# Transformer layer with top-k attention, pooling and a grouped mixture of experts

A Trainium2 kernel in raw Bass, and a series of changes to it. Each change is traced through the code, then its result is given.

The kernel projects 512 tokens, runs attention and pooled mixing, normalises the rows, routes each token to experts and ends with a second layer norm. The 32 experts run as 16 pairs: the GPSIMD queue gathers rows of `h_dram` into `xe`, and the tensor engine transposes them (`rows`), multiplies them (`gate_up`), transposes the activations and multiplies again (`down`). The scalar and vector engines share the moves out of the PSUM banks. The sync queue refills three pairs of weight slots, and the first 14 pairs are stored to `y_dram` while the last two are placed by matmuls with `placeT`. Each engine has its own instruction stream, and counts on named semaphores order the engines and the reuse of buffers and banks.

## The inputs

The reference program's inputs, by name, type and shape:

~~~text
x: float32 [1, 512, 1024]
w_in: float32 [1, 1024, 2632]
w_pool: float32 [1, 4, 128, 128]
pool_scale: float32 [1, 512]
w_out: float32 [1, 1024, 1024]
rel_bias: float32 [32, 8]
ln1_g: float32 [1, 1024]
ln1_b: float32 [1, 1024]
w_r1: float32 [1, 1024, 4]
b_r1: float32 [1, 4]
w_r2: float32 [1, 1024, 32]
b_r2: float32 [1, 32]
w_gate: float32 [1, 32, 1024, 256]
w_up: float32 [1, 32, 1024, 256]
w_down: float32 [1, 32, 256, 1024]
ln2_g: float32 [1, 1024]
ln2_b: float32 [1, 1024]
~~~

## The kernel

This version passes the check below. Parts that the changes do not touch are left out, as marked.

~~~python
import math
from contextlib import ExitStack
import numpy as np
import concourse.bass as bass
from concourse import mybir
F32 = mybir.dt.float32
F32R = mybir.dt.float32r
BF16 = mybir.dt.bfloat16
U32 = mybir.dt.uint32
I32 = mybir.dt.int32
ALU = mybir.AluOpType
ACT = mybir.ActivationFunctionType
AX = mybir.AxisListType
P = 128
SEQ = 512
D = 1024
NT = SEQ // P
KD = D // P
HEADS = 8
HD = 64
AW = HEADS * HD
NA = AW // P
TOPK = min(256, SEQ // 4)
WINDOWS = (2, 4, 8, 16)
PAD = WINDOWS[-1]
BUCKETS = 32
MAX_DIST = 128
Q_OFF, K_OFF, V_OFF, IQ_OFF = 0, AW, 2 * AW, 3 * AW
IK_OFF = IQ_OFF + AW
IW_OFF = IK_OFF + HD
U_OFF = IW_OFF + HEADS
GROUPS = 4
PER_GROUP = 8
NE = GROUPS * PER_GROUP
DE = 256
ME = DE // P
CAP = 64
SLOTS = 6
PAIRS = NE // 2
LAST = PAIRS - 1
KEPT = 2
STORED = PAIRS - KEPT
PAIR_SLOTS = ((2, 3), (1, 0), (4, 5))
EPS = 1e-5
ALPHA = 2.0 ** 0.25
BIG = 1e30
UNUSED = 4096
NONCAUSAL = -1e38
TAKEN = -3e38
TW = SEQ + P
SCALE = HD ** -0.5
def bucket_onehot():
# ... lines 53 to 58 left out
def head_counts():
    t = np.arange(PAD) + 1
    return np.stack([w / np.minimum(t, w) for w in WINDOWS]).astype(np.float32)
def layer_kernel(nc, x, w_in, w_pool, pool_scale, w_out, rel_bias, ln1_g, ln1_b, w_r1, b_r1, w_r2, b_r2,
                 w_gate, w_up, w_down, ln2_g, ln2_b, onehot, headfix, out):
    ctx = ExitStack()
    with ctx:
        base = [(nc.sbuf_base + 63) // 64 * 64]
        KB = 1024
        T_LAG, PV_LAG = 4, 5
        LG = 7
        QKB = 4
        def at(name, offset, shape, dt=F32):
            return nc.alloc_sbuf_tensor_at(name, [P, *shape], dt, offset=base[0] + offset)
        SLOT = 3 * KD * DE * 4
# ... lines 74 to 95 left out
        RB = KD * AW * 4
# ... lines 97 to 112 left out
        OSLOT = 4
# ... lines 114 to 119 left out
        mix_high = at("mix_high", o, [KD, SEQ], F32R)
        xe = [at(f"xe{i}", o + 4 * KB * i, [D]) for i in range(2)]
        xeT = [at(f"xeT{i}", o + 8 * KB + 4 * KB * i, [KD, P]) for i in range(2)]
        o += 16 * KB
        wt_high = [at(f"wt_high{i}", o + 4 * KB * i, [KD, P], F32R) for i in range(2)]
        ptmp = [at(f"ptmp{i}", o + 2176 * i, [PAD + SEQ]) for i in range(2)]
        lg += [at(f"lg{3 + i}", o + 2 * KB * i, [SEQ]) for i in range(4)]
        hT = [at(f"hT{i}", o + 4 * KB * i, [KD, P]) for i in range(2)]
        ye = [at(f"ye{i}", o + 4 * KB * i, [D]) for i in range(2)]
        place_w = at("place_w", o + 4 * KB, [KEPT, NT, 2, CAP])
        o += 8 * KB
        ikT = at("ikT", o, [SEQ])
        score = at("score", o + 2 * KB, [SEQ])
        relu = [at(f"relu{i}", o + 4 * KB + 2 * KB * i, [SEQ]) for i in range(4)]
        bm = [at(f"bm{i}", o + 4 * KB + 2 * KB * i, [SEQ]) for i in range(4)]
        x_again = [[at("x_again0_0", o, [D // 2]), at("x_again0_1", o + 2 * KB, [D // 2])],
                   [at("x_again1_0", o + 4 * KB, [D // 2]), at("x_again1_1", o + 10 * KB, [D // 2])]]
        placeT = at("placeT", o, [KEPT, NT, P])
        sil = [at(f"sil{i}", o + 4 * KB + KB * i, [DE]) for i in range(2)]
        act_row = [at(f"act_row{i}", o + 6 * KB + KB * i, [DE]) for i in range(2)]
        actT = [at(f"actT{i}", o + 8 * KB + KB * i, [ME, P]) for i in range(2)]
        hot_tok = at("hot_tok", o + 6 * KB, [NT, 2, NE])
        hot_rank = at("hot_rank", o + 7 * KB, [NT, 2, NE])
        at_rank = at("at_rank", o + 8 * KB, [NT, 2, CAP])
        iwT = at("iwT", o + 10 * KB, [SEQ])
        o += 12 * KB
        cursor = [o]
        def small(name, shape, dt=F32):
            n = int(np.prod(shape)) * (2 if dt == BF16 else 4)
            t = at(name, cursor[0], shape, dt)
            cursor[0] += (n + 31) // 32 * 32
            return t
        ident = small("ident", [P])
        tri = small("tri", [P])
        ones = small("ones", [P])
# ... lines 155 to 167 left out
        rinv = small("rinv", [8])
        probe = small("probe", [1])
        stats = small("stats", [2, 6])
        mv = small("mv", [2])
# ... lines 172 to 213 left out
        bank = [ctx.enter_context(nc.psum_tensor(f"bank{i}", [P, 512], F32)) for i in range(8)]
        y_dram = nc.dram_tensor("y_rows", (2 * SEQ, D), F32, kind="Internal").ap()
        h_dram = nc.dram_tensor("h_rows", (SEQ, D), F32, kind="Internal").ap()
        row_dram = nc.dram_tensor("bias_rows", (P, HEADS, TW), F32, kind="Internal")
        def sem(name):
            return ctx.enter_context(nc.semaphore(name))
# ... lines 220 to 281 left out
        placeT_ps = sem("placeT_ps")
        placeT_ready = sem("placeT_ready")
        last_ps = sem("last_ps")
        mean_ready = sem("mean_ready")
        std2_ready = sem("std2_ready")
        h_ready = sem("h_ready")
        out_ready = sem("out_ready")
        hT_ps = sem("hT_ps")
# ... lines 290 to 312 left out
        xeT_dve = sem("xeT_dve")
        gu_ps = sem("gu_ps")
        silu_ready = sem("silu_ready")
        act_ready = sem("act_ready")
        actT_ps = sem("actT_ps")
        actT_ready = sem("actT_ready")
        y_ps = sem("y_ps")
        y_lo = sem("y_lo")
        y_hi = sem("y_hi")
        y_stored = [sem(f"y_stored{i}") for i in range(2)]
        y_gathered = [sem(f"y_gathered{t}") for t in range(NT)]
        out_stored = sem("out_stored")
        count_ps = sem("count_ps")
        count_ready = sem("count_ready")
        o_rowsT_ps = sem("o_rowsT_ps")
        o_rowsT_ready = sem("o_rowsT_ready")
        o_w_in = sem("o_w_in")
        o_gu_ps = sem("o_gu_ps")
        o_silu_ready = sem("o_silu_ready")
        o_act_ready = sem("o_act_ready")
        o_weight_ready = sem("o_weight_ready")
        o_y_ps = sem("o_y_ps")
        o_added = sem("o_added")
        o_chain = sem("o_chain")
        group_cols = [IQ_OFF, Q_OFF, K_OFF, U_OFF, V_OFF]
        IQ, Q, K, U, V = range(5)
# ... lines 339 to 342 left out
        LATE = len(tiles) - 2
# ... lines 344 to 353 left out
        NU = len(units)
        def keys(b):
            return P * (b + 1)
        def half_rows(n):
            return slice(CAP * n, CAP * n + CAP)
        def tile_parts(i):
            kind, m = tiles[i]
# ... lines 361 to 365 left out
        FIRST_SPLIT = 16
        mixes = [8, 10, 12, 14]
        def split_of_wo(u):
            c = u // 2 - FIRST_SPLIT // 2
            return None if u % 2 or not 0 <= c < KD else (c // 2, slice(D // 2 * (c % 2), D // 2 * (c % 2) + D // 2))
        def qk_bank(u):
            return u % 2 if u < 20 else u % QKB
        EARLY_ROUNDS = 4
        FIRST_V = tile_no[(V, 0)]
        def half(hh):
            return slice(HD * (hh % 2), HD * (hh % 2) + HD)
        SMALLS = 8 + NA
        LAST_BANKS = ((0, 1), (2, 6), (3, 7), (4, 5))
        block = ctx.enter_context(nc.Block())
        @block.sync
        def _(sp):
# ... lines 382 to 414 left out
            def load_gate_up(e, j, loaded):
                for s, src in enumerate((w_gate, w_up)):
                    sp.dma_start(wgu[j][:, s, :, :], src[0, bass.ds(e, 1), :, :].rearrange("o (p k) f -> p (o k) f", p=P)).then_inc(loaded, 16)
            def load_down(e, j, loaded):
                sp.dma_start(wd[j][:, :, :], w_down[0, bass.ds(e, 1), :, :].rearrange("o (p m) n -> p (o m) n", p=P)).then_inc(loaded, 16)
            def load_expert(e):
                j = PAIR_SLOTS[e // 2 % 3][e % 2]
                load_gate_up(e, j, gu_in_slot[j])
                load_down(e, j, down_in_slot[j])
# ... lines 424 to 427 left out
            def load_x_again(t):
                for i in range(2):
                    sp.dma_start(x_again[t % 2][i][:, :], xv[t][:, D // 2 * i:D // 2 * (i + 1)]).then_inc(x_again_in[t % 2], 16)
            load_x_again(0)
            load_x_again(1)
            for e in (0, 1, 2):
                load_expert(e)
            def store_h(t):
                sp.wait_ge(h_ready, t + 1)
                sp.dma_start(h_dram[P * t:P * t + P, :], h[:, t, :]).then_inc(h_stored, 16)
            for t in range(2):
                sp.wait_ge(res_ready, t + 1)
                load_x_again(t + 2)
                store_h(t)
            sp.wait_ge(out_ps, NT)
            load_expert(3)
            store_h(2)
            load_gate_up(4, PAIR_SLOTS[2][0], gu_in_slot[PAIR_SLOTS[2][0]])
            store_h(3)
            load_down(4, PAIR_SLOTS[2][0], down_in_slot[PAIR_SLOTS[2][0]])
            sp.wait_ge(gathered[0], 16)
            load_expert(5)
            def next_gate_up(p):
                sp.wait_ge(gu_ps, p + 1)
                for n in range(2):
                    j = PAIR_SLOTS[p % 3][n]
                    load_gate_up(2 * (p + 3) + n, j, gu_in_slot[j])
            def next_down(p):
                sp.wait_ge(y_ps, 2 * p + 2)
                for n in range(2):
                    j = PAIR_SLOTS[p % 3][n]
                    load_down(2 * (p + 3) + n, j, down_in_slot[j])
            next_gate_up(0)
            for p in range(PAIRS - 4):
                next_down(p)
                next_gate_up(p + 1)
            next_down(PAIRS - 4)
            sp.wait_ge(y_ps, 2 * (LAST - 1))
            sp.dma_start(g2[:, :], ln2_g[0].partition_broadcast(P)).then_inc(ln2_in, 16)
            sp.dma_start(b2[:, :], ln2_b[0].partition_broadcast(P)).then_inc(ln2_in, 16)
            for i in range(2):
                sp.wait_ge(y_stored[i], 16 * (STORED // 2))
            for t in range(NT):
                for c in range(2):
                    sp.dma_start(yg[t][c][:, :], y_dram[SEQ * c + P * t:SEQ * c + P * t + P, :]).then_inc(y_gathered[t], 16)
            sp.wait_ge(y_ps, 2 * LAST)
            sp.wait_ge(count_ready, 1)
            with sp.If(sp.value_load(mosti[0:1, 0:1], min_val=0, max_val=SEQ) > CAP):
                with sp.Fori(0, NE) as e:
                    sp.wait_ge(o_y_ps, e * NT + 1)
                    load_gate_up(e, OSLOT, o_w_in)
# ... lines 479 to 485 left out
        def _(pool):
            n = [0]
            def link(ins):
                n[0] += 1
                ins.then_inc(pool_chain, 1)
                pool.wait_ge(pool_chain, n[0])
            link(pool.memset(ident[:, :], 0.0))
            link(pool.affine_select(out=ident[:, :], in_=ident[:, :], compare_op=ALU.not_equal, fill=1.0, base=0,
                                    pattern=[[-1, P]], channel_multiplier=1))
            pool.memset(ones[:, :], 1.0).then_inc(consts_ready, 1)
# ... lines 496 to 500 left out
            link(pool.memset(earlier[:, 0, :], 0.0))
            for t, pat, b0, cm in ((iota_e, [[1, NE]], 0, 0), (iota_r, [[1, CAP]], 1, 0)):
                link(pool.iota(t[:, :], pattern=pat, base=b0, channel_multiplier=cm, allow_small_or_imprecise_dtypes=True))
            link(pool.iota(gid[:, :, :], pattern=[[1, GROUPS], [0, PER_GROUP]], base=0, channel_multiplier=0,
# ... lines 505 to 507 left out
            pool.memset(zero[:, :], 0.0).then_inc(zero_ready, 1)
            pool.memset(eps_t[:, :], EPS / ALPHA ** 2).then_inc(zero_ready, 1)
            def tile_low(i):
                if i < FIRST_V:
                    raw, high, low = tile_parts(i)
                    pool.wait_ge(wt_high_ready, i + 1)
                    pool.tensor_tensor(low, raw, high.bitcast(F32), ALU.subtract).then_inc(wt_low_ready, 1)
# ... lines 515 to 575 left out
            for t in range(NT):
                pool.wait_ge(norm_ready, t + 1)
                pool.wait_ge(hT_ps, t + 1)
                link(pool.tensor_tensor(h[:, t, :], h[:, t, :], g1[:, :], ALU.mult))
                pool.tensor_tensor(h[:, t, :], h[:, t, :], b1[:, :], ALU.add).then_inc(h_ready, 1)
            pool.wait_ge(out_ps, NT)
            for i in range(2):
# ... lines 583 to 586 left out
            def gather(p):
                i = p % 2
                if p >= 2:
                    pool.wait_ge(xeT_ps, 2 * (p - 2) + 2)
                pool.indirect_dma_start(out=xe[i][:, :], out_offset=None, in_=h_dram,
                                        in_offset=bass.IndirectOffsetOnAxis(ap=row_from[:, p:p + 1], axis=0),
                                        bounds_check=SEQ - 1, oob_is_err=False).then_inc(gathered[i], 16)
            def store_y(p):
                pool.wait_ge(y_lo, p + 1)
                pool.wait_ge(y_hi, p + 1)
                pool.indirect_dma_start(out=y_dram, out_offset=bass.IndirectOffsetOnAxis(ap=row_to[:, p:p + 1], axis=0),
                                        in_=ye[p % 2][:, :], in_offset=None,
                                        bounds_check=2 * SEQ - 1, oob_is_err=False).then_inc(y_stored[p % 2], 16)
            for p in range(3):
                gather(p)
            pool.wait_ge(row_to_ready, 1)
            pool.wait_ge(y_zeroed, 16)
            for p in range(STORED):
                if p + 3 < PAIRS:
                    gather(p + 3)
                store_y(p)
        @block.scalar
        def _(act):
            act.dma_start(relb[0:BUCKETS, :], rel_bias).then_inc(onehot_in, 16)
            act.dma_start(hot_c[0:BUCKETS, :], onehot).then_inc(onehot_in, 16)
            def tile_high(i):
                if i < FIRST_V:
                    kind, m = tiles[i]
                    raw, high, low = tile_parts(i)
                    if kind == "ik":
                        act.wait_ge(wik_in, 16)
                    elif m == 0:
                        act.wait_ge(group_in[ring_of[kind]], 16 * (kind // 3 + 1))
                    act.activation(high, raw, ACT.Copy).then_inc(wt_high_ready, 1)
            tile_high(0)
            for g in range(2 * NT):
                act.wait_ge(xT_ps, g + 1)
                k0 = 4 * (g % 2)
                act.activation(xT_high[:, k0:k0 + 4, P * (g // 2):P * (g // 2) + P], bank[g % 2][:, :].rearrange("p (k t) -> p k t", k=4),
                               ACT.Copy).then_inc(xT_high_ready, 1)
            tile_high(1)
            for item in front:
                if item[0] == "tile":
# ... lines 630 to 632 left out
                    if kind == "ik":
                        act.activation(ikT[0:HD, :], bank[2][0:HD, :], ACT.Copy)
                        act.activation(ikT[HD:P, :], bank[2][0:HD, :], ACT.Copy)
                        act.activation(iwT[0:HEADS, :], bank[2][HD:HD + HEADS, :], ACT.Copy).then_inc(proj_sb, 1)
                        tile_high(2)
                        continue
                    dst = {IQ: iqT[:, m, :], Q: qT[:, m, :], K: kT[:, m, :],
                           U: uT[:, m, PAD:], V: v_sb[:, m, :]}[kind]
                    act.activation(dst, bank[2 + i % 2][:, :], ACT.Copy).then_inc(proj_sb, 1)
                    tile_high(i + 2)
                    if (kind, m) == (V, 1):
                        act.wait_ge(wo_in[1], 16)
                        act.wait_ge(row_out, 16)
                        for k in range(KD // 2, KD - 2):
                            act.activation(wo_high[k][:, :], wo[1][:, k - KD // 2, :], ACT.Copy).then_inc(wo_high_ready, 1)
                    if (kind, m) == (K, NA - 1):
                        act.wait_ge(group_in[ring_of[V]], 32)
                        for c in range(4):
                            act.activation(v_high[:, 2 * c:2 * c + 2, :], ring[ring_of[V]][:, 2 * c:2 * c + 2, :], ACT.Copy).then_inc(v_high_ready, 1)
                elif item[0] == "score":
                    _, b, j = item
# ... lines 654 to 658 left out
            for u in range(NU + PV_LAG):
                if 0 <= u - T_LAG < NU:
# ... lines 661 to 663 left out
                    if w >= 2:
                        act.wait_ge(pv_ps, w - 1)
                    act.activation(pT[w % 2][:, 0:keys(b)], bank[4 + w % 2][:, 0:keys(b)], ACT.Copy).then_inc(pT_ready, 1)
                if u < NU:
                    b, hh = units[u]
# ... lines 669 to 674 left out
                if u >= PV_LAG and units[u - PV_LAG][1] == HEADS - 1:
                    b = units[u - PV_LAG][0]
                    act.wait_ge(pv_ps, u - PV_LAG + 1)
                    act.activation(mix_high[:, 0:NA, P * b:P * b + P], bank[6 + b % 2][:, :].rearrange("p (m t) -> p m t", m=NA),
                                   ACT.Copy).then_inc(attn_high, 1)
                if u in (4, 8):
                    i = LATE + u // 4 - 1
                    act.wait_ge(proj_ps, i + 1)
                    act.activation(v_sb[:, tiles[i][1], :], bank[2 + i % 2][:, :], ACT.Copy).then_inc(proj_sb, 1)
                if u - 1 in mixes:
                    g = mixes.index(u - 1)
                    act.wait_ge(mixed_ps, g + 1)
                    act.activation(mix_high[:, NA + g, :], bank[3 - g % 2][:, :], ACT.Copy, scale=pscale[:, g:g + 1]).then_inc(mixed_high, 1)
                if u in (9, 11):
                    k = KD - 2 + (u - 9) // 2
                    act.activation(wo_high[k][:, :], wo[1][:, k - KD // 2, :], ACT.Copy).then_inc(wo_high_ready, 1)
                if split_of_wo(u):
                    k, cols = split_of_wo(u)
                    act.wait_ge(wo_in[0], 16)
                    act.activation(wo_high[k][:, cols], wo[0][:, k, cols], ACT.Copy).then_inc(wo_high_ready, 1)
            def normalise(t, k, rows):
                act.wait_ge(var_ready, k + 1)
                act.activation(std[:, :], var_e[:, :], ACT.Sqrt).then_inc(std_ready, 1)
                act.wait_ge(scale_ready, k + 1)
                act.activation(rows, rows, ACT.Identity, bias=nmr[:, 0:1], scale=rstd[:, 0:1]).then_inc(norm_ready, 1)
            def transposed_h(t):
                act.wait_ge(hT_ps, t + 1)
                if t >= 2:
                    act.wait_ge(router_ps, t - 1)
                for k in range(KD // 2):
                    ins = act.activation(hT[t % 2][:, k, :], bank[4][:, P * k:P * k + P], ACT.Identity,
                                         bias=bT[:, k:k + 1], scale=gT[:, k:k + 1])
                ins.then_inc(hT_ready, 1)
# ... lines 708 to 712 left out
            def rows_out(p):
                i = p % 2
                act.wait_ge(xeT_ps, 2 * p + 1)
                if p >= 2:
                    act.wait_ge(gu_ps, p - 1)
                act.activation(xeT[i][:, 0:4, :], bank[0][:, :].rearrange("p (k t) -> p k t", k=4), ACT.Copy).then_inc(xeT_act, 1)
            def silu(p):
                i = p % 2
                act.wait_ge(gu_ps, p + 1)
                if p >= 2:
                    act.wait_ge(act_ready, p - 1)
                act.activation(sil[i][:, :], bank[2 + i][:, 0:DE], ACT.Silu).then_inc(silu_ready, 1)
            def act_out(p):
                i = p % 2
                act.wait_ge(actT_ps, p + 1)
                if p >= 2:
                    act.wait_ge(y_ps, 2 * (p - 2) + 2)
                act.activation(actT[i][:, :, :], bank[6 + i][:, 0:ME * P].rearrange("p (m t) -> p m t", m=ME), ACT.Copy).then_inc(actT_ready, 1)
            def y_out(p):
                act.wait_ge(y_ps, 2 * p + 2)
                if p >= 2:
                    act.wait_ge(y_stored[p % 2], 16 * (p // 2))
                act.activation(ye[p % 2][:, 512:], bank[5][:, :], ACT.Copy).then_inc(y_hi, 1)
            for t in range(NT):
                act.wait_ge(top_ready, t + 1)
                act.activation(ex[:, t, :], gl[:, t, 0:GROUPS], ACT.Exp, bias=neg[:, t, 0:1], accum_out=zs[:, t, 0:1])
                act.activation(zs[:, t, 1:2], em8[:, t, 1:2], ACT.Exp, bias=neg[:, t, 1:2]).then_inc(gate_exp, 1)
            act.activation(probe[:, :], ones[:, 0:1], ACT.Silu)
            act.wait_ge(h_stored, 16 * NT)
            act.wait_ge(hT_ps, NT)
            rows_out(0)
            rows_out(1)
            silu(0)
            act_out(0)
            for q in range(KEPT):
                act.wait_ge(placeT_ps, q + 1)
                act.activation(placeT[:, q, :, :], bank[4 + q][:, :].rearrange("p (t s) -> p t s", t=NT), ACT.Copy).then_inc(placeT_ready, 1)
            for p in range(LAST - 1):
                rows_out(p + 2)
                y_out(p)
                silu(p + 1)
                act_out(p + 1)
            y_out(LAST - 1)
            act.wait_ge(count_ready, 1)
            with act.If(act.value_load(mosti[0:1, 0:1], min_val=0, max_val=SEQ) > CAP):
                for t in range(NT):
                    for k in range(2):
                        act.wait_ge(o_rowsT_ps, 2 * t + k + 1)
                        act.activation(o_rowsT[:, 4 * k:4 * k + 4, P * t:P * t + P], bank[k][:, :].rearrange("p (k t) -> p k t", k=4),
                                       ACT.Copy).then_inc(o_rowsT_ready, 1)
                with act.Fori(0, NE) as e:
                    act.wait_ge(o_gu_ps, e + 1)
                    act.wait_ge(o_act_ready, e + 1)
                    for m in range(ME):
                        act.activation(o_sil[:, m, :], bank[m][:, :], ACT.Silu).then_inc(o_silu_ready, 1)
            silu(LAST)
            act_out(LAST)
            y_out(LAST)
            for t in range(NT):
                act.wait_ge(mean_ready, t + 1)
                act.activation(square[:, :], h[:, t, :], ACT.Square, bias=neg_mean[:, t:t + 1], accum_out=square_sum[:, t:t + 1]).then_inc(act_chain, 1)
                act.wait_ge(act_chain, t + 1)
                act.activation(std2[:, t:t + 1], square_sum[:, t:t + 1], ACT.Sqrt, bias=eps_t[:, 0:1], scale=1.0 / D).then_inc(std2_ready, 1)
        @block.vector
        def _(dve):
            n = [0]
            def link(ins):
                n[0] += 1
                ins.then_inc(dve_chain, 1)
                dve.wait_ge(dve_chain, n[0])
# ... lines 783 to 793 left out
            def topk_round(b):
                s_b = score[:, 0:keys(b)]
                link(dve.max(m8[:, :], s_b))
                link(dve.match_replace(out=s_b, in_to_replace=m8[:, :], in_values=s_b, imm_value=TAKEN))
            def mark_kept(b):
                link(dve.tensor_scalar(keep[b][:, :], score[:, 0:keys(b)], TAKEN / 2, -BIG, ALU.is_gt, ALU.mult))
                dve.sem_inc(keep_ready, 1)
# ... lines 801 to 823 left out
            def wo_second_half_low(k):
                dve.wait_ge(wo_high_ready, k - KD // 2 + 1)
                dve.tensor_tensor(wo_low[1][:, k - KD // 2, :], wo[1][:, k - KD // 2, :], wo_high[k][:, :].bitcast(F32),
                                  ALU.subtract).then_inc(wo_low_dve, 1)
# ... lines 828 to 875 left out
            def statistics(k, rows):
                for i in range(2):
                    link(dve.bn_stats(stats[:, i, :], rows[:, 512 * i:512 * i + 512]))
                link(dve.bn_aggr(mv[:, :], stats[:, :, :]))
                dve.tensor_scalar(var_e[:, :], mv[:, 1:2], EPS, None, ALU.add).then_inc(var_ready, 1)
            def factors(k):
                if k >= 1:
                    dve.wait_ge(norm_ready, k)
                dve.wait_ge(std_ready, k + 1)
                link(dve.reciprocal(rstd[:, :], std[:, :]))
                dve.tensor_scalar(nmr[:, :], mv[:, 0:1], rstd[:, 0:1], -1.0, ALU.mult, ALU.mult).then_inc(scale_ready, 1)
            def transposed_h(t):
                dve.wait_ge(hT_ps, t + 1)
                if t >= 2:
                    dve.wait_ge(router_ps, t - 1)
                for k in range(KD // 2, KD):
                    ins = dve.tensor_scalar(hT[t % 2][:, k, :], bank[5][:, P * (k - KD // 2):P * (k - KD // 2) + P],
                                            gT[:, k:k + 1], bT[:, k:k + 1], ALU.mult, ALU.add)
                ins.then_inc(hT_ready_dve, 1)
            def route(t):
                dve.wait_ge(router_ps, t + 1)
                ps = bank[6 + t % 2][:, 0:GROUPS + NE]
                link(dve.tensor_tensor(gl[:, t, 0:GROUPS], ps[:, 0:GROUPS], br[:, 0:GROUPS], ALU.add))
                dve.tensor_tensor(lf[:, :], ps[:, GROUPS:], br[:, GROUPS:], ALU.add).then_inc(router_sb, 1)
                dve.wait_ge(router_sb, t + 1)
                link(dve.max(gm8[:, :], gl[:, t, :]))
                link(dve.max_index(gi8[:, :], gm8[:, :], gl[:, t, :]))
                link(dve.tensor_copy(gidx[:, :], gi8[:, 0:1]))
                link(dve.tensor_scalar(pen[:, :], gid[:, :, :].rearrange("p g e -> p (g e)"), gidx[:, 0:1], -BIG, ALU.not_equal, ALU.mult))
                link(dve.tensor_tensor(lf[:, :], lf[:, :], pen[:, :], ALU.add))
                link(dve.max(em8[:, t, :], lf[:, :]))
                link(dve.max_index(ei8[:, :], em8[:, t, :], lf[:, :]))
                link(dve.tensor_copy(eidx[:, t, :], ei8[:, 0:2]))
                link(dve.tensor_tensor(hot[:, t, :, :], iota_e[:, :].unsqueeze(1).to_broadcast([P, 2, NE]),
                                       eidx[:, t, :].unsqueeze(2).to_broadcast([P, 2, NE]), ALU.is_equal))
                link(dve.tensor_tensor(hsum[:, t, :], hot[:, t, 0, :], hot[:, t, 1, :], ALU.add))
                dve.sem_inc(hot_ready, 1)
                dve.tensor_tensor(earlier[:, t + 1, :], hsum[:, t, :], earlier[:, t, :], ALU.add).then_inc(earlier_ready, 1)
                dve.wait_ge(earlier_ready, t + 1)
                dve.tensor_tensor(hot_tok[:, t, :, :], hot[:, t, :, :], tok[:, t, :].unsqueeze(2).to_broadcast([P, 2, NE]),
                                  ALU.mult).then_inc(hot_tok_ready, 1)
                link(dve.tensor_scalar(neg[:, t, 0:1], gm8[:, 0:1], -1.0, None, ALU.mult))
                link(dve.tensor_scalar(neg[:, t, 1:2], em8[:, t, 0:1], -1.0, None, ALU.mult))
                dve.sem_inc(top_ready, 1)
# ... lines 920 to 935 left out
            def place(t0, t1, ps):
                ranks_ps = ps.rearrange("p (t e) -> p t e", e=NE)
                for c in range(2):
                    ins = dve.scalar_tensor_tensor(out=hot_rank[:, t0:t1, c, :], in0=ranks_ps, scalar=1.0, in1=hot[:, t0:t1, c, :],
                                                   op0=ALU.add, op1=ALU.mult)
                link(ins)
                link(dve.tensor_reduce(out=rk[:, t0:t1, :], in_=hot_rank[:, t0:t1, :, :], axis=AX.X, op=ALU.add))
                for t in range(t0, t1):
                    ins = dve.tensor_tensor(at_rank[:, t, :, :], iota_r[:, :].unsqueeze(1).to_broadcast([P, 2, CAP]),
                                            rk[:, t, :].unsqueeze(2).to_broadcast([P, 2, CAP]), ALU.is_equal)
                link(ins)
                dve.sem_inc(at_rank_ready, 1)
                dve.tensor_tensor(rank1[:, t0:t1, :], hot_rank[:, t0:t1, 0, :], hot_rank[:, t0:t1, 1, :], ALU.add).then_inc(rank1_ready, 1)
            dve.wait_ge(rank_ps, 1)
            place(0, NT - 1, bank[3][:, 0:NE * (NT - 1)])
            transposed_h(NT - 1)
            route(NT - 1)
            dve.wait_ge(rank_ps, 2)
            place(NT - 1, NT, bank[0][:, 0:NE])
            dve.wait_ge(list_ps, 1)
            link(dve.tensor_scalar(lstf[:, :], bank[2][:, 0:PAIRS], float(UNUSED), None, ALU.add))
            link(dve.tensor_scalar(lsth[:, :], lstf[:, :], float(SEQ), -float(SEQ), ALU.is_ge, ALU.mult))
            dve.tensor_tensor(row_from[:, :], lstf[:, :], lsth[:, :], ALU.add).then_inc(list_ready, 1)
            dve.tensor_copy(row_to[:, :], lstf[:, :]).then_inc(row_to_ready, 1)
            def gated(p):
                i = p % 2
                dve.wait_ge(silu_ready, p + 1)
                if p >= 2:
                    dve.wait_ge(actT_ps, p - 1)
                dve.tensor_tensor(act_row[i][:, :], bank[2 + i][:, DE:2 * DE], sil[i][:, :], ALU.mult).then_inc(act_ready, 1)
            def y_out(p):
                dve.wait_ge(y_ps, 2 * p + 1)
                if p >= 2:
                    dve.wait_ge(y_stored[p % 2], 16 * (p // 2))
                dve.tensor_copy(ye[p % 2][:, 0:512], bank[4][:, :]).then_inc(y_lo, 1)
            def rows_out(p):
                i = p % 2
                dve.wait_ge(xeT_ps, 2 * p + 2)
                if p >= 2:
                    dve.wait_ge(gu_ps, p - 1)
                dve.tensor_copy(xeT[i][:, 4:8, :], bank[1][:, :].rearrange("p (k t) -> p k t", k=4)).then_inc(xeT_dve, 1)
            rows_out(0)
            rows_out(1)
# ... lines 979 to 983 left out
            link(dve.tensor_tensor(wt[:, :, 0], wt[:, :, 0], zs[:, :, 0], ALU.mult))
            link(dve.reciprocal(wt[:, :, 0], wt[:, :, 0]))
            link(dve.tensor_tensor(wt[:, :, 1], wt[:, :, 0], zs[:, :, 1], ALU.mult))
            for c in range(2):
                link(dve.tensor_tensor(last_rank[:, c, :, :], hot[:, :, c, 2 * STORED:NE], rk[:, :, c:c + 1].to_broadcast([P, NT, 2 * KEPT]), ALU.mult))
                link(dve.tensor_tensor(last_wt[:, c, :, :], hot[:, :, c, 2 * STORED:NE], wt[:, :, c:c + 1].to_broadcast([P, NT, 2 * KEPT]), ALU.mult))
            link(dve.tensor_tensor(last_rank[:, 0, :, :], last_rank[:, 0, :, :], last_rank[:, 1, :, :], ALU.add))
            link(dve.tensor_tensor(last_wt[:, 0, :, :], last_wt[:, 0, :, :], last_wt[:, 1, :, :], ALU.add))
            gated(0)
            for q in range(KEPT):
                for t in range(NT):
                    for e in range(2):
                        ins = dve.tensor_scalar(place_w[:, q, t, e, :], iota_r[:, :], last_rank[:, 0, t, 2 * q + e:2 * q + e + 1],
                                                last_wt[:, 0, t, 2 * q + e:2 * q + e + 1], ALU.is_equal, ALU.mult)
                ins.then_inc(place_ready, 1)
            for p in range(LAST - 1):
                rows_out(p + 2)
                y_out(p)
                gated(p + 1)
            y_out(LAST - 1)
            with dve.If(dve.value_load(mosti[0:1, 0:1], min_val=0, max_val=SEQ) > CAP):
                dve.wait_ge(rank1_ready, 2)
                for t in range(NT):
                    dve.tensor_scalar(scr[:, :], hot[:, t, 0, :], wt[:, t, 0:1], None, ALU.mult).then_inc(o_chain, 1)
                    dve.wait_ge(o_chain, 3 * t + 1)
                    dve.scalar_tensor_tensor(out=scr[:, :], in0=hot[:, t, 1, :], scalar=wt[:, t, 1:2], in1=scr[:, :],
                                             op0=ALU.mult, op1=ALU.add).then_inc(o_chain, 1)
                    dve.wait_ge(o_chain, 3 * t + 2)
                    dve.scalar_tensor_tensor(out=over[:, t, :], in0=rank1[:, t, :], scalar=float(CAP), in1=scr[:, :],
                                             op0=ALU.is_gt, op1=ALU.mult).then_inc(o_chain, 1)
                    dve.wait_ge(o_chain, 3 * t + 3)
                dve.sem_inc(o_added, 1)
                dve.sem_inc(o_act_ready, 1)
                with dve.Fori(0, NE) as e:
                    dve.wait_ge(o_added, e * NT + 1)
                    dve.tensor_copy(over_e[:, :], over[:, :, bass.ds(e, 1)].rearrange("p t o -> p (t o)")).then_inc(o_weight_ready, 1)
                    dve.wait_ge(o_silu_ready, e * ME + ME)
# ... lines 1021 to 1025 left out
                    for t in range(NT):
                        dve.wait_ge(o_y_ps, e * NT + t + 2)
                        for c in range(2):
                            hv = h[:, t, 512 * c:512 * c + 512]
                            ins = dve.scalar_tensor_tensor(out=hv, in0=bank[4 + 2 * (t % 2) + c][:, :], scalar=over_e[:, t:t + 1], in1=hv,
                                                           op0=ALU.mult, op1=ALU.add)
                        ins.then_inc(o_added, 1)
            def add_stored(t):
                dve.wait_ge(y_gathered[t], 32)
                for c in range(2):
                    link(dve.scalar_tensor_tensor(out=h[:, t, :], in0=yg[t][c][:, :], scalar=wt[:, t, c:c + 1], in1=h[:, t, :],
                                                  op0=ALU.mult, op1=ALU.add))
# ... lines 1038 to 1047 left out
            def finish(t):
                dve.wait_ge(std2_ready, t + 1)
                link(dve.reciprocal(rstd2[:, t:t + 1], std2[:, t:t + 1]))
                dve.scalar_tensor_tensor(out=yg[t][1][:, :], in0=yg[t][0][:, :], scalar=rstd2[:, t:t + 1], in1=b2[:, :],
                                         op0=ALU.mult, op1=ALU.add).then_inc(out_ready, 1)
# ... lines 1053 to 1065 left out
        def _(pe):
# ... lines 1067 to 1211 left out
            def ranks(t0, t1, out):
                pe.wait_ge(hot_ready, t1)
                pe.matmul(out, tri[:, :], hsum[:, t0:t1, :], start=True, stop=False)
                return pe.matmul(out, ones[:, :], earlier[:, t0:t1, :], start=False, stop=True)
# ... lines 1216 to 1236 left out
            def rows(p):
                i = p % 2
                pe.wait_ge(gathered[i], 16 * (p // 2) + 16)
                if p:
                    pe.wait_ge(xeT_act, p)
                    pe.wait_ge(xeT_dve, p)
                xv = xe[i][:, :].rearrange("t (p k) -> t k p", k=KD)
                for k in range(KD):
                    ins = pe.transpose(bank[k // 4][:, P * (k % 4):P * (k % 4) + P], xv[:, k, :], ident[:, :])
                    if k % 4 == 3:
                        ins.then_inc(xeT_ps, 1)
            def gate_up(p):
                i = p % 2
                slots = PAIR_SLOTS[p % 3]
                pe.wait_ge(xeT_act, p + 1)
                pe.wait_ge(xeT_dve, p + 1)
                for j in slots:
                    pe.wait_ge(gu_in_slot[j], 32 * (p // 3) + 32)
                for k in range(KD):
                    for n in range(2):
                        ins = pe.matmul(bank[2 + i][half_rows(n), :], xeT[i][:, k, half_rows(n)], wgu[slots[n]][:, :, k, :], start=k == 0, stop=k == KD - 1)
                ins.then_inc(gu_ps, 1)
            def transpose_act(p):
                i = p % 2
                pe.wait_ge(act_ready, p + 1)
                if p >= 2:
                    pe.wait_ge(actT_ready, p - 1)
                av = act_row[i][:, :].rearrange("t (p m) -> t m p", m=ME)
                for m in range(ME):
                    ins = pe.transpose(bank[6 + i][:, P * m:P * m + P], av[:, m, :], ident[:, :])
                ins.then_inc(actT_ps, 1)
            def down(p):
                i = p % 2
                for j in PAIR_SLOTS[p % 3]:
                    pe.wait_ge(down_in_slot[j], 16 * (p // 3) + 16)
                pe.wait_ge(actT_ready, p + 1)
                for c in range(2):
                    if p:
                        pe.wait_ge((y_lo, y_hi)[c], p)
                    for m in range(ME):
                        for n in range(2):
                            ins = pe.matmul(bank[4 + c][half_rows(n), :], actT[i][:, m, half_rows(n)], wd[PAIR_SLOTS[p % 3][n]][:, m, 512 * c:512 * c + 512],
                                            start=m == 0, stop=m == ME - 1)
                    ins.then_inc(y_ps, 1)
            rows(0)
            gate_up(0)
            rows(1)
            transpose_act(0)
            for q in range(KEPT):
                pe.wait_ge(place_ready, q + 1)
                for t in range(NT):
                    ins = pe.transpose(bank[4 + q][:, P * t:P * t + P], place_w[:, q, t, :, :].rearrange("p n s -> p (n s)"), ident[:, :])
                ins.then_inc(placeT_ps, 1)
            pe.wait_ge(placeT_ready, KEPT)
            for p in range(LAST - 1):
                rows(p + 2)
                down(p)
                gate_up(p + 1)
                transpose_act(p + 1)
            down(LAST - 1)
            pe.wait_ge(count_ready, 1)
            with pe.If(pe.value_load(mosti[0:1, 0:1], min_val=0, max_val=SEQ) > CAP):
                pe.wait_ge(y_lo, LAST)
                pe.wait_ge(y_hi, LAST)
                pe.wait_ge(xeT_act, PAIRS)
                pe.wait_ge(xeT_dve, PAIRS)
                for t in range(NT):
                    for k in range(2):
                        if t:
                            pe.wait_ge(o_rowsT_ready, 2 * t + k - 1)
                        for q in range(4):
                            ins = pe.transpose(bank[k][:, P * q:P * q + P], h[:, t, :].rearrange("p (c k) -> p k c", k=KD)[:, 4 * k + q, :], ident[:, :])
                        ins.then_inc(o_rowsT_ps, 1)
                pe.wait_ge(o_rowsT_ready, 2 * NT)
                pe.sem_inc(o_y_ps, 1)
                with pe.Fori(0, NE) as e:
                    pe.wait_ge(o_w_in, e * 48 + 48)
                    pe.wait_ge(o_act_ready, e + 1)
                    pe.wait_ge(o_added, e * NT + 1)
                    for s in range(2):
                        for m in range(ME):
# ... lines 1318 to 1320 left out
                    pe.wait_ge(o_act_ready, e + 2)
                    for t in range(NT):
                        if t >= 2:
                            pe.wait_ge(o_added, e * NT + t)
                        for c in range(2):
                            for m in range(ME):
                                ins = pe.matmul(bank[4 + 2 * (t % 2) + c][:, :], o_act[:, m, P * t:P * t + P], wd[OSLOT][:, m, 512 * c:512 * c + 512],
                                                start=m == 0, stop=m == ME - 1)
                        ins.then_inc(o_y_ps, 1)
                pe.wait_ge(o_added, NE * NT + 1)
            def place_rows(t, p):
                for c in range(2):
                    pe.wait_ge((y_lo, y_hi)[c], p + 1)
                    ins = pe.matmul(bank[LAST_BANKS[t][c]][:, :], placeT[:, p - STORED, t, :], ye[p % 2][:, 512 * c:512 * c + 512],
                                    start=p == STORED, stop=p == LAST)
                    if p == LAST:
                        ins.then_inc(last_ps, 1)
            pe.wait_ge(xeT_act, PAIRS)
            pe.wait_ge(xeT_dve, PAIRS)
            for t in range(2):
                place_rows(t, STORED)
            gate_up(LAST)
            transpose_act(LAST)
            down(LAST)
            for t in range(2):
                place_rows(t, LAST)
            for t in range(2, NT):
                place_rows(t, STORED)
                place_rows(t, LAST)
_INS = ['x', 'w_in', 'w_pool', 'pool_scale', 'w_out', 'rel_bias', 'ln1_g', 'ln1_b', 'w_r1', 'b_r1', 'w_r2', 'b_r2',
        'w_gate', 'w_up', 'w_down', 'ln2_g', 'ln2_b']
def kernel(**inputs):
# ... lines 1353 to 1355 left out
    from concourse.bass_utils import run_bass_kernel_spmd as _run
    nc = _bacc.Bacc("TRN2", target_bir_lowering=False, num_devices=1)
    arrays, args = {}, []
    given = {name: inputs[name] for name in _INS}
    given["onehot"] = bucket_onehot()
    given["headfix"] = head_counts()
    for name, a in given.items():
        a = _np.ascontiguousarray(a)
        arrays[f"in_{name}_dram"] = a
        args.append(nc.dram_tensor(f"in_{name}_dram", a.shape, _mybir.dt.from_np(a.dtype), kind="ExternalInput").ap())
    args.append(nc.dram_tensor("out_0_dram", (1, SEQ, D), _mybir.dt.float32, kind="ExternalOutput").ap())
# ... lines 1367 to 1370 left out
~~~

## The check

Each version is built for the chip and then run in the instruction-level simulator with its race detector on. The run must end, and the outputs must be finite and agree with the reference within bounds. A version can fail by a data race (a PSUM bank conflict among them), a semaphore race, a deadlock, NaN or inf, wrong values, a read of memory that it has not written, or a refusal by the build. The simulator fills memory that was never written with NaN and refuses most reads of bytes that still belong to an earlier tile.

## Change 1, to the kernel above

This one passes the check and is taken as given; a later change starts from it.

~~~diff
--- before.py
+++ after.py
@@ -40,6 +40,7 @@
 LAST = PAIRS - 1
 KEPT = 2
 STORED = PAIRS - KEPT
+PLACE = 4
 PAIR_SLOTS = ((2, 3), (1, 0), (4, 5))
 EPS = 1e-5
 ALPHA = 2.0 ** 0.25
@@ -126,7 +127,6 @@
         lg += [at(f"lg{3 + i}", o + 2 * KB * i, [SEQ]) for i in range(4)]
         hT = [at(f"hT{i}", o + 4 * KB * i, [KD, P]) for i in range(2)]
         ye = [at(f"ye{i}", o + 4 * KB * i, [D]) for i in range(2)]
-        place_w = at("place_w", o + 4 * KB, [KEPT, NT, 2, CAP])
         o += 8 * KB
         ikT = at("ikT", o, [SEQ])
         score = at("score", o + 2 * KB, [SEQ])
@@ -135,6 +135,7 @@
         x_again = [[at("x_again0_0", o, [D // 2]), at("x_again0_1", o + 2 * KB, [D // 2])],
                    [at("x_again1_0", o + 4 * KB, [D // 2]), at("x_again1_1", o + 10 * KB, [D // 2])]]
         placeT = at("placeT", o, [KEPT, NT, P])
+        place_w = at("place_w", o + 10 * KB, [NT, 2, CAP])
         sil = [at(f"sil{i}", o + 4 * KB + KB * i, [DE]) for i in range(2)]
         act_row = [at(f"act_row{i}", o + 6 * KB + KB * i, [DE]) for i in range(2)]
         actT = [at(f"actT{i}", o + 8 * KB + KB * i, [ME, P]) for i in range(2)]
@@ -744,14 +745,14 @@
             rows_out(1)
             silu(0)
             act_out(0)
-            for q in range(KEPT):
-                act.wait_ge(placeT_ps, q + 1)
-                act.activation(placeT[:, q, :, :], bank[4 + q][:, :].rearrange("p (t s) -> p t s", t=NT), ACT.Copy).then_inc(placeT_ready, 1)
             for p in range(LAST - 1):
                 rows_out(p + 2)
+                silu(p + 1)
                 y_out(p)
-                silu(p + 1)
                 act_out(p + 1)
+                if 0 <= p - PLACE < KEPT:
+                    act.wait_ge(placeT_ps, p - PLACE + 1)
+                    act.activation(placeT[:, p - PLACE, :, :], bank[6 + p % 2][:, :].rearrange("p (t s) -> p t s", t=NT), ACT.Copy).then_inc(placeT_ready, 1)
             y_out(LAST - 1)
             act.wait_ge(count_ready, 1)
             with act.If(act.value_load(mosti[0:1, 0:1], min_val=0, max_val=SEQ) > CAP):
@@ -768,6 +769,7 @@
             silu(LAST)
             act_out(LAST)
             y_out(LAST)
+            act.activation(probe[:, :], eps_t[:, :], ACT.Sqrt)
             for t in range(NT):
                 act.wait_ge(mean_ready, t + 1)
                 act.activation(square[:, :], h[:, t, :], ACT.Square, bias=neg_mean[:, t:t + 1], accum_out=square_sum[:, t:t + 1]).then_inc(act_chain, 1)
@@ -946,9 +948,9 @@
                 link(ins)
                 dve.sem_inc(at_rank_ready, 1)
                 dve.tensor_tensor(rank1[:, t0:t1, :], hot_rank[:, t0:t1, 0, :], hot_rank[:, t0:t1, 1, :], ALU.add).then_inc(rank1_ready, 1)
+            transposed_h(NT - 1)
             dve.wait_ge(rank_ps, 1)
             place(0, NT - 1, bank[3][:, 0:NE * (NT - 1)])
-            transposed_h(NT - 1)
             route(NT - 1)
             dve.wait_ge(rank_ps, 2)
             place(NT - 1, NT, bank[0][:, 0:NE])
@@ -990,16 +992,19 @@
             link(dve.tensor_tensor(last_rank[:, 0, :, :], last_rank[:, 0, :, :], last_rank[:, 1, :, :], ALU.add))
             link(dve.tensor_tensor(last_wt[:, 0, :, :], last_wt[:, 0, :, :], last_wt[:, 1, :, :], ALU.add))
             gated(0)
-            for q in range(KEPT):
-                for t in range(NT):
-                    for e in range(2):
-                        ins = dve.tensor_scalar(place_w[:, q, t, e, :], iota_r[:, :], last_rank[:, 0, t, 2 * q + e:2 * q + e + 1],
-                                                last_wt[:, 0, t, 2 * q + e:2 * q + e + 1], ALU.is_equal, ALU.mult)
-                ins.then_inc(place_ready, 1)
             for p in range(LAST - 1):
+                if 0 <= p - PLACE < KEPT:
+                    q = p - PLACE
+                    if q:
+                        dve.wait_ge(placeT_ps, q)
+                    for t in range(NT):
+                        for e in range(2):
+                            ins = dve.tensor_scalar(place_w[:, t, e, :], iota_r[:, :], last_rank[:, 0, t, 2 * q + e:2 * q + e + 1],
+                                                    last_wt[:, 0, t, 2 * q + e:2 * q + e + 1], ALU.is_equal, ALU.mult)
+                    ins.then_inc(place_ready, 1)
                 rows_out(p + 2)
+                gated(p + 1)
                 y_out(p)
-                gated(p + 1)
             y_out(LAST - 1)
             with dve.If(dve.value_load(mosti[0:1, 0:1], min_val=0, max_val=SEQ) > CAP):
                 dve.wait_ge(rank1_ready, 2)
@@ -1282,16 +1287,17 @@
             gate_up(0)
             rows(1)
             transpose_act(0)
-            for q in range(KEPT):
-                pe.wait_ge(place_ready, q + 1)
-                for t in range(NT):
-                    ins = pe.transpose(bank[4 + q][:, P * t:P * t + P], place_w[:, q, t, :, :].rearrange("p n s -> p (n s)"), ident[:, :])
-                ins.then_inc(placeT_ps, 1)
-            pe.wait_ge(placeT_ready, KEPT)
             for p in range(LAST - 1):
                 rows(p + 2)
+                gate_up(p + 1)
                 down(p)
-                gate_up(p + 1)
+                if 0 <= p - PLACE < KEPT:
+                    pe.wait_ge(place_ready, p - PLACE + 1)
+                    for t in range(NT):
+                        ins = pe.transpose(bank[6 + p % 2][:, P * t:P * t + P], place_w[:, t, :, :].rearrange("p n s -> p (n s)"), ident[:, :])
+                    ins.then_inc(placeT_ps, 1)
+                if 0 <= p - PLACE - 1 < KEPT:
+                    pe.wait_ge(placeT_ready, p - PLACE)
                 transpose_act(p + 1)
             down(LAST - 1)
             pe.wait_ge(count_ready, 1)
~~~

## Change 2, on top of change 1

~~~diff
--- before.py
+++ after.py
@@ -460,8 +460,10 @@
                     load_down(2 * (p + 3) + n, j, down_in_slot[j])
             next_gate_up(0)
             for p in range(PAIRS - 4):
+                if p + 1 < PAIRS - 4:
+                    next_gate_up(p + 1)
                 next_down(p)
-                next_gate_up(p + 1)
+            next_gate_up(PAIRS - 4)
             next_down(PAIRS - 4)
             sp.wait_ge(y_ps, 2 * (LAST - 1))
             sp.dma_start(g2[:, :], ln2_g[0].partition_broadcast(P)).then_inc(ln2_in, 16)
~~~

On the sync queue, each `next_gate_up(p + 1)` except the last is now issued before `next_down(p)` rather than after it. Two things are to be checked: whether each `gu_ps` wait is reached without needing a `wd` load queued behind it, and whether each `wgu` and `wd` slot is refilled only after the matmuls of the pair that last used it.

In step p, `next_gate_up(p + 1)` waits for `gu_ps` at p + 2. On the tensor engine `gate_up(p + 1)` stands before `down(p)`, so the last user of `wd` ahead of it is `down(p - 1)`. At p = 5 the wait for 7 needs `wd` of pair 4, loaded by `next_down(1)`, and `wgu` of pair 6, loaded by `next_gate_up(3)`. Both precede it in the queue, and pairs 0 to 2 were loaded before the loop. `next_down(5)` needs `down(5)`, whose `wd` came from `next_down(2)`. No wait needs a load behind it, and the calls still cover 0 to 12 once each.

`next_gate_up(p)` refills `PAIR_SLOTS[p % 3]` after `gu_ps` reaches p + 1, raised by the last of the 16 matmuls of `gate_up(p)`. The Trainium skill's page "TensorE: Matmul & The Clock Gate" says matmuls complete in program order, so all 16 have read the slots. `next_down(p)` waits for `y_ps` at 2p + 2, both column halves of `down(p)`. Each refill carries its own guard, whichever call is issued first.

Verdict: it passes the check.

Result: the version passed the check.

## Change 3, on top of change 2

~~~diff
--- before.py
+++ after.py
@@ -747,14 +747,14 @@
             rows_out(1)
             silu(0)
             act_out(0)
+            for q in range(KEPT):
+                act.wait_ge(placeT_ps, q + 1)
+                act.activation(placeT[:, q, :, :], bank[4 + q][:, :].rearrange("p (t s) -> p t s", t=NT), ACT.Copy).then_inc(placeT_ready, 1)
             for p in range(LAST - 1):
                 rows_out(p + 2)
+                y_out(p)
                 silu(p + 1)
-                y_out(p)
                 act_out(p + 1)
-                if 0 <= p - PLACE < KEPT:
-                    act.wait_ge(placeT_ps, p - PLACE + 1)
-                    act.activation(placeT[:, p - PLACE, :, :], bank[6 + p % 2][:, :].rearrange("p (t s) -> p t s", t=NT), ACT.Copy).then_inc(placeT_ready, 1)
             y_out(LAST - 1)
             act.wait_ge(count_ready, 1)
             with act.If(act.value_load(mosti[0:1, 0:1], min_val=0, max_val=SEQ) > CAP):
~~~

On the scalar engine, the `placeT` copies move ahead of the pair loop and read `bank[4 + q]`, and `y_out(p)` again precedes `silu(p + 1)`. Two things are to be checked: whether `placeT_ps` can reach `q + 1` before the scalar engine enters its pair loop, and whether `bank[4 + q]` holds the transposed `place_w` when it is copied.

Ahead of its pair loop the scalar engine now has `rows_out(0)`, `rows_out(1)`, `silu(0)`, `act_out(0)` and a wait for `placeT_ps` at 1. The tensor engine raises that count under `if 0 <= p - PLACE < KEPT:`, first at p = 4, so it must finish steps 0 to 3 beforehand. In step 0, `rows(2)` and `gate_up(1)` need `xeT_act` at 2, and `down(0)` needs `actT_ready` at 1; both are supplied before the wait.

Then `transpose_act(1)` needs `act_ready` at 2. `gated(0)` gave 1, and `gated(1)` needs `silu_ready` at 2. `silu(0)` gave 1, and `silu(1)` lies in the scalar loop, behind the wait for `placeT_ps`, which is 0. The tensor engine waits for the vector engine, that for the scalar engine, and that for the tensor engine.

The transposes go to `bank[6 + p % 2]`, banks 6 and 7, while banks 4 and 5 take the output of `down`. Copying `bank[4 + q]` would put expert outputs into `placeT`. This second fault is never reached, because both copies stand behind the wait that is never met.

Verdict: it deadlocks.

Result: the version deadlocked.

~~~text
DeadlockException: Deadlock detected!
simulate(): machine quiescent with 13 timeline(s) still parked — deadlock:
  Core 0: PE waits for DVE, DVE waits for ACT, ACT waits for PE.
  The program has branches, so an instruction said to be still to come may never run.
  Core 0: PE is stuck at I-4128 (Matmult, kernel.py:1273): act_ready (Sem214) is 1 and must be >= 2. DVE I-2427 (TensorTensor, kernel.py:969) would add 1, but DVE is stuck at it; 14 more instructions would add to it.
  Core 0: DVE is stuck at I-2427 (TensorTensor, kernel.py:969): silu_ready (Sem213) is 1 and must be >= 2. ACT I-1340 (Activation, kernel.py:727) would add 1, but comes 5 instructions after I-1331, where ACT is stuck; 14 more instructions would add to it.
[cut]
~~~

## Change 4, on top of change 2

~~~diff
--- before.py
+++ after.py
@@ -127,6 +127,7 @@
         lg += [at(f"lg{3 + i}", o + 2 * KB * i, [SEQ]) for i in range(4)]
         hT = [at(f"hT{i}", o + 4 * KB * i, [KD, P]) for i in range(2)]
         ye = [at(f"ye{i}", o + 4 * KB * i, [D]) for i in range(2)]
+        place_w = at("place_w", o + 4 * KB, [KEPT, NT, 2, CAP])
         o += 8 * KB
         ikT = at("ikT", o, [SEQ])
         score = at("score", o + 2 * KB, [SEQ])
@@ -747,14 +748,14 @@
             rows_out(1)
             silu(0)
             act_out(0)
+            for q in range(KEPT):
+                act.wait_ge(placeT_ps, q + 1)
+                act.activation(placeT[:, q, :, :], bank[4 + q][:, :].rearrange("p (t s) -> p t s", t=NT), ACT.Copy).then_inc(placeT_ready, 1)
             for p in range(LAST - 1):
                 rows_out(p + 2)
+                y_out(p)
                 silu(p + 1)
-                y_out(p)
                 act_out(p + 1)
-                if 0 <= p - PLACE < KEPT:
-                    act.wait_ge(placeT_ps, p - PLACE + 1)
-                    act.activation(placeT[:, p - PLACE, :, :], bank[6 + p % 2][:, :].rearrange("p (t s) -> p t s", t=NT), ACT.Copy).then_inc(placeT_ready, 1)
             y_out(LAST - 1)
             act.wait_ge(count_ready, 1)
             with act.If(act.value_load(mosti[0:1, 0:1], min_val=0, max_val=SEQ) > CAP):
~~~

An earlier allocation named `place_w` is added over part of the `ye` region, and the scalar engine copies `placeT` from `bank[4 + q]` before its pair loop, with `y_out(p)` before `silu(p + 1)`. Two things are to be checked: whether both `place_w` allocations are accepted and the intended one is used, and whether `placeT_ps` can reach `q + 1` before that loop begins.

The added tensor is 2 × 4 × 2 × 64 × 4 = 4096 bytes at `o + 4 * KB`, exactly the bytes of `ye[1]`. `at` places tensors by `offset`, and overlays such as `hT` and `ye` at one `o` are normal here. The Python name `place_w` is bound again, after `o += 8 * KB`, to the `[NT, 2, CAP]` tensor at `o + 10 * KB`. `place_w[:, t, e, :]` and `place_w[:, t, :, :]` address that one, so no instruction uses the earlier tensor and `ye[1]` is undisturbed.

Before its loop the scalar engine now waits for `placeT_ps` at 1, with `silu` issued once. The tensor engine first raises `placeT_ps` in step p = 4. In step 0 it gets through `down(0)` and meets `transpose_act(1)`, which needs `act_ready` at 2 and finds 1. `gated(1)` would supply it but needs `silu_ready` at 2, also 1. `silu(1)` is in the scalar loop, behind the wait. The three engines wait in a ring.

The copies also name `bank[4 + q]`, while the transposes fill banks 6 and 7. That second fault stays behind the unmet wait.

Verdict: it deadlocks.

Result: the version deadlocked.

~~~text
DeadlockException: Deadlock detected!
simulate(): machine quiescent with 13 timeline(s) still parked — deadlock:
  Core 0: PE waits for DVE, DVE waits for ACT, ACT waits for PE.
  The program has branches, so an instruction said to be still to come may never run.
  Core 0: PE is stuck at I-4129 (Matmult, kernel.py:1274): act_ready (Sem214) is 1 and must be >= 2. DVE I-2428 (TensorTensor, kernel.py:970) would add 1, but DVE is stuck at it; 14 more instructions would add to it.
  Core 0: DVE is stuck at I-2428 (TensorTensor, kernel.py:970): silu_ready (Sem213) is 1 and must be >= 2. ACT I-1341 (Activation, kernel.py:728) would add 1, but comes 5 instructions after I-1332, where ACT is stuck; 14 more instructions would add to it.
[cut]
~~~
